# A change to a kernel

A Trainium2 kernel in Tile for eight cores. Each change is traced through the code before it is run; then its result is given, and at the end why.

## The reference

~~~python
import jax, jax.numpy as jnp
from jax import lax
import numpy as np
D_MODEL = 1024
BATCH = 1
SEQ = 512
DEPTH = 2
CHUNK = 128
SGU_GROUPS = 8
SGU_WIDTH = D_MODEL
SGU_GROUP_DIM = SGU_WIDTH // SGU_GROUPS
SB_HEADS = 8
SB_HEAD_DIM = 128
SB_WIDTH = SB_HEADS * SB_HEAD_DIM
Q_BLOCK = 128
D_FF = 4 * D_MODEL
CONV_WIDTH = 3
N_MOD = 6
EPS = 1e-6
IN_COLS = 2 * SGU_WIDTH + 3 * SB_WIDTH + 2 * D_MODEL
kernel_name = "hybrid_sgu_stickbreaking_convffn_trunk"
def _rmsnorm(x, g):
    xf = x.astype(jnp.float32)
    y = xf * lax.rsqrt(jnp.mean(xf * xf, axis=-1, keepdims=True) + EPS)
    return (y * g.astype(jnp.float32)).astype(x.dtype)
def _layernorm(x, g):
    xf = x.astype(jnp.float32)
    mu = jnp.mean(xf, axis=-1, keepdims=True)
    var = jnp.mean(jnp.square(xf - mu), axis=-1, keepdims=True)
    return ((xf - mu) * lax.rsqrt(var + EPS) * g.astype(jnp.float32)).astype(x.dtype)
def _modulate(h, shift, scale):
    return h * (1.0 + scale[:, None, :]) + shift[:, None, :]
def _chunked_sgu(u, v, g_sgu, w_spatial, b_spatial):
    b, s, _ = v.shape
    vn = _layernorm(v, g_sgu)
    vc = vn.reshape(b, s // CHUNK, CHUNK, SGU_GROUPS, SGU_GROUP_DIM)
    causal = jnp.tril(jnp.ones((CHUNK, CHUNK), dtype=bool))
    w_masked = jnp.where(causal[None], w_spatial, 0.0).astype(v.dtype)
    f = jnp.einsum('gts,bcsgd->bctgd', w_masked, vc)
    f = f + jnp.transpose(b_spatial, (1, 0)).astype(v.dtype)[None, None, :, :, None]
    return u * f.reshape(b, s, SGU_WIDTH)
def _stick_breaking_attention(q, k, v):
    b, h, s, dh = q.shape
    nb = s // Q_BLOCK
    scale = SB_HEAD_DIM ** -0.5
    qf = q.astype(jnp.float32) * scale
    kf = k.astype(jnp.float32)
    vf = v.astype(jnp.float32)
    outs = []
    for i in range(nb):
        kv_len = (i + 1) * Q_BLOCK
        qb = qf[:, :, i * Q_BLOCK:kv_len]
        z = jnp.einsum('bhqd,bhkd->bhqk', qb, kf[:, :, :kv_len])
        q_pos = i * Q_BLOCK + jnp.arange(Q_BLOCK)
        mask = jnp.arange(kv_len)[None, :] < q_pos[:, None]
        log_1m_beta = jnp.where(mask, jax.nn.log_sigmoid(-z), 0.0)
        suffix = lax.cumsum(log_1m_beta, axis=3, reverse=True)
        attn = jnp.exp(jnp.where(mask, z + suffix, -jnp.inf))
        outs.append(jnp.einsum('bhqk,bhkd->bhqd', attn, vf[:, :, :kv_len]))
    out = jnp.concatenate(outs, axis=2)
    out = jnp.transpose(out, (0, 2, 1, 3)).reshape(b, s, h * dh)
    return out.astype(v.dtype)
def _token_mixer(h, w_in, g_sgu, w_spatial, b_spatial, w_a_out, w_b_out, w_o):
    b, s, _ = h.shape
    proj = h @ w_in
    split_at = np.cumsum([SGU_WIDTH, SGU_WIDTH, SB_WIDTH, SB_WIDTH, SB_WIDTH, D_MODEL])
    u_a, v_a, q_b, k_b, v_b, gate_a, gate_b = jnp.split(proj, split_at, axis=-1)
    y_a = _chunked_sgu(jax.nn.gelu(u_a, approximate=False), jax.nn.gelu(v_a, approximate=False),
                       g_sgu, w_spatial, b_spatial) @ w_a_out
    to_heads = lambda t: jnp.transpose(t.reshape(b, s, SB_HEADS, SB_HEAD_DIM), (0, 2, 1, 3))
    y_b = _stick_breaking_attention(to_heads(q_b), to_heads(k_b), to_heads(v_b)) @ w_b_out
    merged = jax.nn.sigmoid(gate_a) * y_a + jax.nn.sigmoid(gate_b) * y_b
    return merged @ w_o
def _conv_ffn(h, w_up, conv_w, conv_b, w_down):
    s = h.shape[1]
    up = h @ w_up
    up_p = jnp.pad(up, ((0, 0), (CONV_WIDTH - 1, 0), (0, 0)))
    conv = conv_b[None, None, :]
    for kk in range(CONV_WIDTH):
        conv = conv + conv_w[kk][None, None, :] * up_p[:, kk:kk + s, :]
    a, bval = jnp.split(conv, 2, axis=-1)
    return (jax.nn.gelu(a, approximate=True) * bval) @ w_down
def setup_float32(seed: int = 0) -> dict:
    key = jax.random.key(0)
    ks = jax.random.split(key, 20)
    L, D = DEPTH, D_MODEL
    nrm = lambda k, shape, sc: jax.random.normal(k, shape, jnp.float32) * sc
    return {
        "x": nrm(ks[0], (BATCH, SEQ, D), 1.0),
        "c": nrm(ks[1], (BATCH, D), 1.0),
        "w_ada": nrm(ks[2], (L, D, N_MOD * D), 0.1 * D ** -0.5),
        "b_ada": nrm(ks[3], (L, N_MOD * D), 0.05),
        "g_pre_mix": 1.0 + nrm(ks[4], (L, D), 0.05),
        "g_post_mix": 1.0 + nrm(ks[5], (L, D), 0.05),
        "g_pre_ffn": 1.0 + nrm(ks[6], (L, D), 0.05),
        "g_post_ffn": 1.0 + nrm(ks[7], (L, D), 0.05),
        "w_in": nrm(ks[8], (L, D, IN_COLS), D ** -0.5),
        "g_sgu": 1.0 + nrm(ks[9], (L, SGU_WIDTH), 0.05),
        "w_spatial": nrm(ks[10], (L, SGU_GROUPS, CHUNK, CHUNK), CHUNK ** -0.5),
        "b_spatial": 1.0 + nrm(ks[11], (L, SGU_GROUPS, CHUNK), 0.1),
        "w_a_out": nrm(ks[12], (L, SGU_WIDTH, D), SGU_WIDTH ** -0.5),
        "w_b_out": nrm(ks[13], (L, SB_WIDTH, D), SB_WIDTH ** -0.5),
        "w_o": nrm(ks[14], (L, D, D), D ** -0.5),
        "w_up": nrm(ks[15], (L, D, 2 * D_FF), D ** -0.5),
        "conv_w": nrm(ks[16], (L, CONV_WIDTH, 2 * D_FF), CONV_WIDTH ** -0.5),
        "conv_b": nrm(ks[17], (L, 2 * D_FF), 0.02),
        "w_down": nrm(ks[18], (L, D_FF, D), D_FF ** -0.5),
    }
def reference_float32(x, c, w_ada, b_ada, g_pre_mix, g_post_mix, g_pre_ffn, g_post_ffn,
              w_in, g_sgu, w_spatial, b_spatial, w_a_out, w_b_out, w_o,
              w_up, conv_w, conv_b, w_down):
    c_act = jax.nn.silu(c)
    for l in range(DEPTH):
        mod = c_act @ w_ada[l] + b_ada[l]
        shift_m, scale_m, gate_m, shift_f, scale_f, gate_f = jnp.split(mod, N_MOD, axis=-1)
        h = _modulate(_rmsnorm(x, g_pre_mix[l]), shift_m, scale_m)
        y = _token_mixer(h, w_in[l], g_sgu[l], w_spatial[l], b_spatial[l],
                         w_a_out[l], w_b_out[l], w_o[l])
        x = x + (1.0 + gate_m)[:, None, :] * _rmsnorm(y, g_post_mix[l])
        h = _modulate(_rmsnorm(x, g_pre_ffn[l]), shift_f, scale_f)
        y = _conv_ffn(h, w_up[l], conv_w[l], conv_b[l], w_down[l])
        x = x + (1.0 + gate_f)[:, None, :] * _rmsnorm(y, g_post_ffn[l])
    return x
_drawn_inputs = setup_float32
def setup_float32(seed=0):
    import zlib
    import numpy as np
    out = dict(_drawn_inputs(seed))
    spreads = {}
    factors = {}
    for name, (base, spread) in spreads.items():
        noise = np.random.default_rng([zlib.crc32(name.encode()), seed]).standard_normal(out[name].shape)
        drawn = base * np.exp(spread * noise) if base else spread * noise
        out[name] = __import__('jax').numpy.asarray(drawn.astype(out[name].dtype))
    for name, factor in factors.items():
        out[name] = (out[name] * factor).astype(out[name].dtype)
    return out
def setup_inputs():
    return {k: jnp.asarray(v).astype(jnp.bfloat16) for k, v in setup_float32(0).items()}
def reference(**inputs):
    out = reference_float32(**{k: v.astype(jnp.float32) for k, v in inputs.items()})
    return jax.tree.map(lambda v: v.astype(jnp.bfloat16), out)
~~~

## The kernel

This version passes the check below. Parts that the changes do not touch are left out, as marked.

~~~python
from contextlib import ExitStack
from itertools import zip_longest
import numpy as np
import ml_dtypes
import concourse.bass as bass
from concourse import mybir
C3 = ("core_a", "core_b", "hbm")
AF = mybir.ActivationFunctionType
ALU = mybir.AluOpType
BF = mybir.dt.bfloat16
F32 = mybir.dt.float32
I32 = mybir.dt.int32
EPS = 1e-6
GROUPS = [list(range(8))]
NOSYNC = mybir.DependencyInfo(mybir.DependencyClass.NoSync, mybir.DependencyReason.DATA)
SYNC = mybir.DependencyInfo(mybir.DependencyClass.Sync, mybir.DependencyReason.DATA)
def input_shard_spec():
    return {
        "w_a_out": (None, None, C3),
        "w_b_out": (None, None, C3),
        "w_o": (None, C3, None),
        "w_down": (None, C3, None),
        "w_spatial": (None, C3, None, None),
        "b_spatial": (None, C3, None),
        "g_sgu": (None, C3),
    }
# ... lines 27 to 37 left out
    hi = np.float32(ml_dtypes.bfloat16(EPS))
# ... lines 39 to 43 left out
def kernel(tc, ins, outs):
    nc = tc.nc
    pid = nc.sync.partition_id()
    V, S, P, T = nc.vector, nc.scalar, nc.gpsimd, nc.tensor
# ... lines 48 to 54 left out
    ):
        loads, depth, gate = [], [6], []
        def ld(out, in_):
            d = nc.sync.dma_start(out=out, in_=in_)
            if len(loads) >= depth[0]:
                tc.add_manual_dep(d.ins, loads[-depth[0]].ins.name, SYNC, reason="load depth")
            if gate:
                tc.add_manual_dep(d.ins, gate.pop().ins.name, SYNC, reason="load gate")
            loads.append(d)
            return d
        gathered = {n + str(l): xp.tile([128, 8, nt], F32, name=f"e_{n}{l}")
                    for l in range(2) for n, nt in (("a0", 2), ("a1", 4))}
        hmix, hffn, ufa, ata = ([xp.tile([128, 8, 256], BF, name=f"{n}{h}") for h in range(2)]
                                for n in ("hmix", "hffn", "ufa", "ata"))
        stall = [xp.tile([128, 8, 4], F32, name=f"sta{h}") for h in range(2)]
        rcm = [xp.tile([128, 2, 1024], BF, name=f"rcm{h}") for h in range(2)]
        landing = [*gathered.values(), *hmix, *hffn, *ufa, *ata, *stall, *rcm]
        cc = everything.enter_context(tc.collective(replica_groups=GROUPS, shared_outs=[t[:] for t in landing], sems=38))
        sems = iter(cc.sems)
        def exchange(out, in_, pattern, acquire, a2a=False, sizes=None):
            s = next(sems)
            inc = cc.remote_dma_broadcast_einops(out, in_, remote_sem=s, sizes=sizes, **{"rearrange" if a2a else "repeat": pattern})
            cc.wait_inc(s, inc, acquire=[acquire])
        ctab = nc.inline_tensor(_const_table(), name="ctab")
        cst = wp.tile([128, 128 * 9 + 80], BF, name="cst")
        crow = wp.tile([128, 8], BF, name="crow")
        ld(crow[:], ins["c"][0].rearrange("(p k) -> p k", k=8))
        ada0, ada1 = [None, None], [None, None]
        def load_ada0(l):
            ada0[l] = wp.tile([128, 8, 256], BF, name=f"ada0_{l}", tag="ada0")
            src = ins["w_ada"][l, :, 0:2048].rearrange("(p k) (r c) -> p k r c", k=8, r=8)
            ld(ada0[l][:], src[:, :, bass.ds(pid, 1), :].rearrange("p k r c -> p k (r c)"))
        def load_ada1(l):
            ada1[l] = wp.tile([128, 8, 512], BF, name=f"ada1_{l}", tag="ada1")
            src = ins["w_ada"][l, :, 2048:6144].rearrange("(p k) (r c) -> p k r c", k=8, r=8)
            for k in range(0, 8, 2):
                ld(ada1[l][:, k:k + 2], src[:, k:k + 2, bass.ds(pid, 1), :].rearrange("p k r c -> p k (r c)"))
        load_ada0(0)
        x0 = wp.tile([32, 2, 1024], BF, name="x0")
# ... lines 94 to 100 left out
        rows = wp.tile([64, 128], BF, name="rows")
        rows2 = wp.tile([128, 128], BF, name="rows2")
        cvr = wp.tile([16, 512], BF, name="cvr")
        wsp = wp.tile([128, 2, 128], BF, name="wsp")
        bsp = wp.tile([128, 2, 128], BF, name="bsp")
# ... lines 106 to 109 left out
        kon = wp.tile([128, 2], F32, name="kon")
# ... lines 111 to 114 left out
        win = [wp.tile([128, 8, 7, 128], BF, name=f"win{l}", tag=f"win{l}") for l in range(2)]
        wao = [wp.tile([128, 8, 128], BF, name=f"wao{l}") for l in range(2)]
        wbo = [wp.tile([128, 8, 128], BF, name=f"wbo{l}") for l in range(2)]
        woo = [wp.tile([128, 1024], BF, name=f"woo{l}") for l in range(2)]
        wup = [wp.tile([128, 8, 2, 512], BF, name="wup0"), None]
        wdn = [wp.tile([128, 4, 1024], BF, name=f"wdn{l}") for l in range(2)]
        def load_win(l, pieces):
            v = ins["w_in"][l].rearrange("(k p) (s r c) -> p k s r c", p=128, s=7, r=8)
            for s, k0, k1 in pieces:
                ld(win[l][:, k0:k1, s], v[:, k0:k1, s, bass.ds(pid, 1), :].rearrange("p k r c -> p k (r c)"))
        def load_mix(l):
            for w, nm in ((wao, "w_a_out"), (wbo, "w_b_out")):
                for k in (slice(0, 4), slice(4, 8)):
                    ld(w[l][:, k], ins[nm][l].rearrange("(k p) n -> p k n", p=128)[:, k])
            ld(woo[l][:], ins["w_o"][l])
        def load_ffn(l):
            if l == 1:
                wup[1] = wp.tile([128, 8, 2, 512], BF, name="wup1", tag="win0")
            v = ins["w_up"][l].rearrange("(k p) (s r c) -> p k s r c", p=128, s=2, r=8)
            for k in range(0, 8, 2):
                for s in range(2):
                    ld(wup[l][:, k:k + 2, s], v[:, k:k + 2, s, bass.ds(pid, 1), :].rearrange("p k r c -> p k (r c)"))
        def load_down(l):
            for j in range(4):
                ld(wdn[l][:, j:j + 1], ins["w_down"][l].rearrange("(j p) n -> p j n", p=128)[:, j:j + 1])
        depth[0] = 3
        rT = wp.tile([128, 64], F32, name="rT")
        rT2 = wp.tile([128, 98], F32, name="rT2")
        cvT = wp.tile([128, 16, 4], F32, name="cvT")
        wst = wp.tile([128, 2, 128], BF, name="wst")
        def small_first():
            pr2 = psm.tile([128, 98], F32, name="pr2", tag="ps")
            T.matmul(pr2[:], rows2[0:98, :], cst[0:98, 0:98], start=True, stop=True)
            S.activation(rT2[:], pr2[:], AF.Copy)
            pr = psm.tile([128, 64], F32, name="pr", tag="ps")
            T.matmul(pr[:], rows[:], cst[0:64, 0:64], start=True, stop=True)
            S.activation(rT[:], pr[:], AF.Copy)
        def small_wsp():
            pw = psm.tile([128, 2, 128], F32, name="pw", tag="ps")
            for l in range(2):
                T.matmul(pw[:, l], wsp[:, l], ident, start=True, stop=True)
            V.tensor_tensor(wst[:], pw[:], lower.unsqueeze(1).broadcast_to([128, 2, 128]), ALU.mult)
        def small_conv():
            pc = psm.tile([128, 4, 16], F32, name="pc", tag="ps")
            for j in range(4):
                T.matmul(pc[:, j], cvr[:, j * 128:j * 128 + 128], cst[0:16, 0:16], start=True, stop=True)
            V.tensor_copy(cvT[:], pc[:].rearrange("p j i -> p i j"))
        def gvec(v, l):
            return rT[:, (v * 2 + l) * 8:(v * 2 + l) * 8 + 8]
        def convw(l, kk):
            o = (l * 3 + kk) * 2
            return cvT[:, o:o + 2].rearrange("p s j -> p (s j)")
        def convb(l):
            return cvT[:, 12 + 2 * l:14 + 2 * l].rearrange("p s j -> p (s j)")
        cth = wp.tile([128, 8], F32, name="cth")
        S.activation(cth[:], crow[:], AF.Tanh, scale=0.5)
        csg = wp.tile([128, 8], F32, name="csg")
        V.tensor_scalar(csg[:], cth[:], 0.5, 0.5, ALU.mult, ALU.add)
        cact = wp.tile([128, 8], BF, name="cact")
        V.tensor_tensor(cact[:], csg[:], crow[:], ALU.mult)
        raw, started = {}, []
        def ada_send(l, piece):
            w, nt = (ada0[l], 2) if piece == 0 else (ada1[l], 4)
            name = f"a{piece}{l}"
            ps = psm.tile([128, nt], F32, name="ps_" + name, tag="ps")
# ... lines 180 to 183 left out
            mine = xp.tile([128, nt], F32, name="m_" + name)
# ... lines 185 to 188 left out
        mixA, mixB, mixG, ffnA, ffnB, ffnG = ([None, None] for _ in range(6))
        def scale_of(l, raw, off, v, name, E):
            t1 = wp.tile([128, 8], F32, name=name)
            E.tensor_tensor(t1[:], raw, rT2[:, l * 48 + off:l * 48 + off + 8], ALU.add)
            E.tensor_scalar(t1[:], t1[:], 1.0, None, ALU.add)
            E.tensor_tensor(t1[:], t1[:], gvec(v, l), ALU.mult)
            return t1
        def shift_of(l, raw, off, name, E):
            t1 = wp.tile([128, 8], F32, name=name)
            E.tensor_tensor(t1[:], raw, rT2[:, l * 48 + off:l * 48 + off + 8], ALU.add)
            return t1
        def ada_first(l, E=P):
            e = raw[l, 0]
            mixB[l] = shift_of(l, e[:, 0:8], 0, f"mixB{l}", E)
            mixA[l] = scale_of(l, e[:, 8:16], 8, 0, f"mixA{l}", E)
        def ada_second(l, E=P):
            e = raw[l, 1]
            mixG[l] = scale_of(l, e[:, 0:8], 16, 1, f"mixG{l}", E)
            ffnB[l] = shift_of(l, e[:, 8:16], 24, f"ffnB{l}", E)
            ffnA[l] = scale_of(l, e[:, 16:24], 32, 2, f"ffnA{l}", E)
            ffnG[l] = scale_of(l, e[:, 24:32], 40, 3, f"ffnG{l}", E)
        xT = [wp.tile([128, 8, 2, 16], F32, name=f"xT{h}") for h in range(2)]
# ... lines 211 to 214 left out
        px = [psm.tile([128, 8, 32], F32, name="px", tag="ps") for h in range(2)]
# ... lines 216 to 218 left out
        def rsqrt_ops(v, n, tag):
            y = wk.tile([128, n], F32, name="ry" + tag, tag="ry" + tag)
            a = wk.tile([128, n], F32, name="ra" + tag, tag="ra" + tag)
            q = wk.tile([128, n], F32, name="rq" + tag, tag="rq" + tag)
# ... lines 223 to 231 left out
        def interleave(*lists):
            for ops in zip_longest(*lists):
                for op in ops:
                    if op is not None:
                        op()
        def rsqrt(v, n, tag):
            y, ops = rsqrt_ops(v, n, tag)
            interleave(ops)
            return y
        def square(src):
            sq = wk.tile([128, 8, 32], BF, name="sq", tag="sq")
            S.activation(sq[:].rearrange("p k (c t) -> p k c t", c=2), src, AF.Square)
            return sq
        def mean_sq(sq):
            ps = psm.tile([128, 32], F32, name="pms", tag="ps")
            for k in range(8):
                T.matmul(ps[:], oned, sq[:, k], start=k == 0, stop=False)
            T.matmul(ps[:], epsb, neg1[0:2, 0:32], start=False, stop=True)
            return ps
        def bk(vec):
            return vec[:].unsqueeze(2).broadcast_to([128, 8, 32])
        def bt(r):
            return r[:].unsqueeze(1).broadcast_to([128, 8, 32])
        def flat(t):
            return t[:].rearrange("p k c t -> p k (c t)")
        foldf = wp.tile([128, 128], F32, name="foldf")
        P.tensor_copy(foldf[:], fold)
        hsend = [xp.tile([128, 8, 32], BF, name=f"hs{h}") for h in range(2)]
        stin = [xp.tile([128, 4], F32, name=f"sti{h}") for h in range(2)]
        ufs = [xp.tile([128, 256], BF, name=f"ufs{h}") for h in range(2)]
        ats = [xp.tile([128, 256], BF, name=f"ats{h}") for h in range(2)]
        pts = [xp.tile([128, 2, 1024], BF, name=f"pts{h}") for h in range(2)]
        kT = [wp.tile([128, 512], BF, name=f"kT{l}") for l in range(2)]
        vb = [wp.tile([128, 4, 128], BF, name=f"vb{l}") for l in range(2)]
        halo = [wp.tile([128, 8, 2], F32, name=f"halo{l}") for l in range(2)]
        def section(w, h, out):
            for k in range(8):
                T.matmul(out, w(k), hmix[h][:, k], start=k == 0, stop=k == 7)
        table = ["gelu_and_others"]
        def use_table(name):
            if table[0] != name:
                table[0] = name
                S.preload_act_table_set(name)
        GELU, LNEXP, GELU_T = "gelu_and_others", "natural_log_exp_and_others", "gelu_apprx_tanh_and_others"
        taps = [wp.tile([128, 256], F32, name=f"tap{i}") for i in range(4)]
        for t in taps:
            P.memset(t[:, 0:1], 0.0)
        class Half:
            def __init__(self, l, h):
                self.l, self.h, self.ups, self.cv = l, h, {}, {}
            def ag(self, dst, src, pattern):
                out = dst[:].rearrange("p k (r t) -> p k r t", r=8) if "k" in pattern else dst[:]
                exchange(out, src[:], pattern, dst[:])
            def a2a(self, dst, src):
                exchange(dst[:], src[:], "R (S t) c f -> S (R t) c f", dst[:], a2a=True)
            def N0(self):
                h = self.h
                self.sq = square(px[h][:].rearrange("p k (t c) -> p k c t", c=2))
                r = rsqrt(mean_sq(self.sq), 32, "n")
                self.xa = wk.tile([128, 8, 32], F32, name="xa", tag="xa")
                V.tensor_tensor(self.xa[:].rearrange("p k (c t) -> p k c t", c=2), px[h][:].rearrange("p k (t c) -> p k c t", c=2),
                                r[:].rearrange("p (c t) -> p c t", c=2).unsqueeze(1).broadcast_to([128, 8, 2, 16]), ALU.mult)
            def N01(self):
                S.activation(xT[self.h][:], px[self.h][:].rearrange("p k (t c) -> p k c t", c=2), AF.Copy)
            def N00(self):
                self.times(bk(mixA[0]), mixB[0], hmix)
            def times(self, factor, B, dst):
                h, xa = self.h, self.xa
                V.tensor_tensor(xa[:], xa[:], factor, ALU.mult)
                self.sent = V.tensor_tensor(hsend[h][:].rearrange("p k (t c) -> p k c t", c=2),
                                xa[:].rearrange("p k (c t) -> p k c t", c=2),
                                B[:].unsqueeze(2).unsqueeze(3).broadcast_to([128, 8, 2, 16]), ALU.add)
                self.ag(dst[h], hsend[h], "R p k t -> S p k R t")
            def newton_ops(self):
                self.r, ops = rsqrt_ops(self.ms, 32, "n")
                return ops
            def newton(self):
                interleave(self.newton_ops())
            def N1(self):
                self.ms = mean_sq(self.sq)
            def N2n(self):
                self.newton()
            def N2t(self):
                self.times(bt(self.r), mixB[self.l], hmix)
            def WvP(self):
                self.Wv0()
                self.Wv1()
            def Wv0(self):
                self.pv = []
                self.Wvc(0)
            def Wv1(self):
                self.Wvc(1)
            def Wvc(self, c):
                h, W = self.h, win[self.l]
                pv = psm.tile([128, 2, 128], F32, name="pv", tag="ps")
                for k in range(8):
                    T.matmul(pv[:], hmix[h][:, k, c * 128:c * 128 + 128], W[:, k, 1:5:3], start=k == 0, stop=k == 7)
                self.pv.append(pv)
            def WvE(self):
                l, h = self.l, self.h
                use_table(GELU)
                vg = self.vg = wk.tile([128, 2, 128], F32, name="vg", tag="vg")
                jk = wk.tile([128, 128], BF, name="jk", tag="jk", bufs=1)
                for c in range(2):
                    pv = self.pv[c]
                    S.activation(vg[:, c], pv[:, 0], AF.Gelu, accum_out=stin[h][:, 2 * c:2 * c + 1])
                    V.tensor_copy(vb[l][:, 2 * h + c], pv[:, 1])
                    V.scalar_tensor_tensor(jk[:], vg[:, c], 1.0, vg[:, c], ALU.mult, ALU.mult,
                                           accum_out=stin[h][:, 2 * c + 1:2 * c + 2])
                self.ag(stall[h], stin[h], "R p f -> S p R f")
            def WuP(self):
                W = win[self.l]
                self.pu = psm.tile([128, 256], F32, name="pu", tag="ps")
                section(lambda k: W[:, k, 0], self.h, self.pu[:])
            def WuE(self):
                use_table(GELU)
                ug = self.ug = wk.tile([128, 256], BF, name="ug", tag="ug")
                S.activation(ug[:], self.pu[:], AF.Gelu)
            def WgP(self, g):
                W = win[self.l]
                if g == 0:
                    self.pg = []
                self.pg.append(psm.tile([128, 256], F32, name="pg", tag="ps"))
                section(lambda k: W[:, k, 5 + g], self.h, self.pg[g][:])
            def WgE(self):
                if table[0] != GELU_T:
                    use_table(GELU)
                th = self.th = wk.tile([128, 2, 256], F32, name="th", tag="th")
                for g in range(2):
                    S.activation(th[:, g], self.pg[g][:], AF.Tanh, scale=0.5)
            def Wg0(self):
                self.WgP(0)
            def Wg1(self):
                self.WgP(1)
            def Wv(self):
                self.WvP()
                self.WvE()
            def Wu(self):
                self.WuP()
                self.WuE()
            def Wg(self):
                self.WgP(0)
                self.WgP(1)
                self.WgE()
            def Wq(self):
                W = win[self.l]
                pq = psm.tile([128, 256], F32, name="pq", tag="ps")
                qT = self.qT = wk.tile([128, 256], BF, name="qT", tag="qT")
                section(lambda k: W[:, k, 2], self.h, pq[:])
                S.activation(qT[:], pq[:], AF.Copy, scale=128.0 ** -0.5)
            def Wk(self):
                l, W, h = self.l, win[self.l], self.h
                pk = psm.tile([128, 256], F32, name="pk", tag="ps")
                section(lambda k: W[:, k, 3], h, pk[:])
                S.activation(kT[l][:, 256 * h:256 * h + 256], pk[:], AF.Copy)
            def Wqk(self):
                self.Wq()
                self.Wk()
            def LNa_ops(self):
                h = self.h
                ss = wk.tile([128, 2, 2], F32, name="ss", tag="ss")
                mu = self.mu = wk.tile([128, 2], F32, name="mu", tag="mu")
                m2 = wk.tile([128, 2], F32, name="m2", tag="m2")
                var = wk.tile([128, 2], F32, name="var", tag="var")
                rs = self.rs = wk.tile([128, 2], F32, name="rs", tag="rs")
# ... lines 397 to 404 left out
                ]
            def LNa(self):
                interleave(self.LNa_ops())
            def LNb(self):
                vg, mu, rs = self.vg, self.mu, self.rs
                vn = self.vn = wk.tile([128, 2, 128], BF, name="vn", tag="vn")
                for c in range(2):
                    V.tensor_scalar(vn[:, c], vg[:, c], mu[:, c:c + 1], rs[:, c:c + 1], ALU.subtract, ALU.mult)
            def LNf(self):
                l, h, vn = self.l, self.h, self.vn
                pf = psm.tile([128, 2, 128], F32, name="pf", tag="ps")
                for c in range(2):
                    T.matmul(pf[:, c], vn[:, c], wst[:, l], start=True, stop=True)
                ff = wk.tile([128, 2, 128], BF, name="ff", tag="ff")
                V.scalar_tensor_tensor(ff[:], pf[:], rT2[:, 96 + l:97 + l],
                                       bsp[:, l].unsqueeze(1).broadcast_to([128, 2, 128]), ALU.mult, ALU.add)
                V.tensor_tensor(ufs[h][:], ff[:].rearrange("p a b -> p (a b)"), self.ug[:], ALU.mult)
                self.ag(ufa[h], ufs[h], "R p f -> S p R f")
            def Z1(self):
                l, h = self.l, self.h
                nb = self.nb = 2 * h + 2
                groups = self.groups = [[0, 1]] if h == 0 else [[0, 1], [2, 3]]
                qlo = self.qlo = {j: max(0, (j - 2 * h) * 128) for j in range(nb)}
                slot = self.slot = {}
                for gi, g in enumerate(groups):
                    off = 0
                    for j in g:
                        slot[j] = (gi, off, 256 - qlo[j])
                        off += 256 - qlo[j]
                self.pz, self.spl = {}, {}
                order = list(reversed(list(enumerate(groups))))
                for gi, g in order:
                    n = sum(slot[j][2] for j in g)
                    z = self.pz[gi] = psm.tile([128, n], F32, name=f"z{gi}", tag="ps")
                    for j in g:
                        _, o, w = slot[j]
                        T.matmul(z[:, o:o + w], kT[l][:, j * 128:j * 128 + 128], self.qT[:, qlo[j]:256],
                                 start=j == g[0], stop=False, skip_group_check=True)
                self.order = order
            def Z1m(self):
                self.zc = {}
                for gi, g in self.order:
                    zc = self.zc[gi] = wk.tile([128, sum(self.slot[j][2] for j in g)], F32, name="zc", tag=f"zc{gi}")
                    V.tensor_scalar(zc[:], self.pz[gi][:], 30.0, None, ALU.min)
            def Z1e(self):
                use_table(LNEXP)
                for gi, g in self.order:
                    zc = self.zc[gi]
                    S.activation(zc[:], zc[:], AF.Exp)
                    S.activation(zc[:], zc[:], AF.Ln, bias=1.0)
            def Z1xg(self, i):
                h, slot = self.h, self.slot
                gi, g = self.order[i]
                sp = self.spl[gi] = wk.tile([128, sum(slot[j][2] for j in g)], BF, name="sp", tag=f"sp{gi}")
                V.tensor_tensor(sp[:], self.zc[gi][:], self.pz[gi][:], ALU.max)
                for j in g:
                    if j >= 2 * h:
                        o = slot[j][1]
                        V.tensor_tensor(sp[:, o:o + 128], sp[:, o:o + 128], m01, ALU.mult)
            def Z1x(self):
                for i in range(len(self.order)):
                    self.Z1xg(i)
            def Z1x0(self):
                self.Z1xg(0)
            def Z1x1(self):
                self.Z1xg(1)
            def Z2(self):
                h, nb, slot, qlo, spl = self.h, self.nb, self.slot, self.qlo, self.spl
                use_table(LNEXP)
                self.att = {}
                for gi, g in reversed(list(enumerate(self.groups))):
                    n = sum(slot[j][2] for j in g)
                    z = self.pz[gi]
                    for j in reversed(g):
                        if j >= 2 * h:
# ... lines 480 to 489 left out
                    at = self.att[gi] = wk.tile([128, n], BF, name="at", tag=f"at{gi}")
                    S.activation(at[:], z[:], AF.Exp)
            def Z3(self):
                l, h, nb, slot, qlo = self.l, self.h, self.nb, self.slot, self.qlo
                pav = psm.tile([128, 256], F32, name="pav", tag="ps")
                for j in range(nb):
                    gi, o, w = slot[j]
                    T.matmul(pav[:, qlo[j]:256], vb[l][:, j], self.att[gi][:, o:o + w],
                             start=j == 0, stop=j == nb - 1, skip_group_check=True)
                S.activation(ats[h][:], pav[:], AF.Copy)
                self.ag(ata[h], ats[h], "R p f -> S p R f")
            def Yg(self, g, w, act):
                py = psm.tile([128, 256], F32, name="py", tag="ps")
                for r in range(8):
                    T.matmul(py[:], w[:, r], act[:, r], start=r == 0, stop=r == 7)
                V.scalar_tensor_tensor(self.th[:, g], self.th[:, g], 1.0, py[:], ALU.add, ALU.mult)
            def Y0(self):
                self.Yg(0, wao[self.l], ufa[self.h])
            def Y1(self):
                self.Yg(1, wbo[self.l], ata[self.h])
                mg = self.mg = wk.tile([128, 256], BF, name="mg", tag="mg")
                V.tensor_tensor(mg[:], self.th[:, 0], self.th[:, 1], ALU.add)
            def Y(self):
                self.Y0()
                self.Y1()
            def evac(self, pps, scale, on_act):
                h = self.h
                for i, pp in enumerate(pps):
                    o = pts[h][:, i // 2, (i % 2) * 512:(i % 2) * 512 + 512]
                    if i in on_act:
                        S.activation(o, pp[:], AF.Copy, scale=scale)
                    else:
                        V.tensor_scalar(o, pp[:], scale, None, ALU.mult)
                self.a2a(rcm[h], pts[h])
            def WO(self):
                mgv = self.mg[:].rearrange("p (i c) -> p c i", c=2)
                pps = [psm.tile([128, 512], F32, name="pp", tag="ps") for _ in range(4)]
                for i, pp in enumerate(pps):
                    n = i % 2
                    T.matmul(pp[:], mgv[:, i // 2], woo[self.l][:, n * 512:n * 512 + 512], start=True, stop=True)
                self.evac(pps, 0.5, (0, 2))
            def R0(self, recv, G, late=False):
                yp = psm.tile([128, 8, 2, 16], F32, name="yp", tag="ps")
                for k in range(8):
                    for c in range(2):
                        self.last_sum = T.matmul(yp[:, k, c], recv[:, c, k * 128:k * 128 + 128], s16, start=True, stop=True)
                self.sqy = square(yp[:])
                self.yp, self.G = yp, G
                if not late:
                    self.R0g()
            def R0g(self):
                yg = self.yg = wk.tile([128, 8, 32], F32, name="yg", tag="yg")
                V.tensor_tensor(yg[:], flat(self.yp), bk(self.G), ALU.mult)
            def R1p(self):
                self.ms = mean_sq(self.sqy)
            def R1x(self, out=None):
                h, yg = self.h, self.yg
                V.tensor_tensor(yg[:], yg[:], bt(self.r), ALU.mult)
                x = flat(xT[h])
                if out is None:
                    V.tensor_tensor(x, x, yg[:], ALU.add)
                else:
                    V.tensor_tensor(out[:], x, yg[:], ALU.add)
            def R1s(self, A, to):
                h = self.h
                to.sq = square(xT[h][:])
                to.xa = wk.tile([128, 8, 32], F32, name="xa", tag="xa")
                P.tensor_tensor(to.xa[:], flat(xT[h]), bk(A), ALU.mult)
            def M0(self):
                self.R0(rcm[self.h], mixG[self.l])
            def M0l(self):
                self.R0(rcm[self.h], mixG[self.l], True)
            def M1p(self):
                self.R1p()
            def M1n(self):
                self.newton()
            def M1x(self):
                self.R1x()
            def M1s(self):
                self.R1s(ffnA[self.l], self)
            def M2p(self):
                self.ms = mean_sq(self.sq)
            def M2n(self):
                self.newton()
            def M2t(self):
                self.times(bt(self.r), ffnB[self.l], hffn)
            def corr0(self):
                l = self.l
                corr = self.corr = wk.tile([128, 8, 2], F32, name="corr", tag="corr")
                cw = wk.tile([128, 8], F32, name="cw", tag="cw")
                V.tensor_tensor(corr[:, :, 1], convw(l, 0), halo[l][:, :, 1], ALU.mult)
                V.tensor_tensor(cw[:], convw(l, 1), halo[l][:, :, 1], ALU.mult)
                V.tensor_tensor(corr[:, :, 0], convw(l, 0), halo[l][:, :, 0], ALU.mult)
                V.tensor_tensor(corr[:, :, 0], corr[:, :, 0], cw[:], ALU.add)
            def up(self, j, s):
                l, h = self.l, self.h
                i = s * 4 + j
                pu = psm.tile([128, 256], F32, name="pup", tag="ps")
                for k in range(8):
                    self.last_up = T.matmul(pu[:], wup[l][:, k, s, j * 128:j * 128 + 128], hffn[h][:, k], start=k == 0, stop=k == 7)
                return pu, i, convw(l, 0)[:, i:i + 1], convw(l, 1)[:, i:i + 1], convw(l, 2)[:, i:i + 1], convb(l)[:, i:i + 1]
            def UaP(self, j):
                self.ups[j, 0] = self.up(j, 0)
            def UbP(self, j):
                self.ups[j, 1] = self.up(j, 1)
            def seam(self, i, y, u):
                if self.h == 0:
                    V.tensor_copy(halo[self.l][:, i], u[:, 254:256])
                else:
                    V.tensor_tensor(y[:, 0:2], y[:, 0:2], self.corr[:, i], ALU.add)
            def conv_act(self, j, s):
                u, i, w0, w1, w2, wb = self.ups.pop((j, s))
                y = wk.tile([128, 256], F32, name=f"cy{s}", tag=f"cy{s}")
                S.activation(y[:], u[:], AF.Identity, bias=wb, scale=w2)
                t1 = taps[2 * s + j % 2]
                S.activation(t1[:, 1:256], u[:, 0:255], AF.Copy, scale=w1)
                self.cv[j, s] = u, i, w0, y, t1
            def conv_vec(self, j, s):
                u, i, w0, y, t1 = self.cv.pop((j, s))
                V.scalar_tensor_tensor(y[:, 2:256], u[:, 0:254], w0, y[:, 2:256], ALU.mult, ALU.add)
                self.seam(i, y, u)
                z = y if s == 0 else wk.tile([128, 256], BF, name="cz", tag="cz")
                P.tensor_tensor(z[:], y[:], t1[:], ALU.add)
                return z
            def UaA(self, j):
                use_table(GELU_T)
                if j == 0:
                    self.act = wk.tile([128, 4, 256], BF, name="act", tag="act")
                    if self.h == 1:
                        self.corr0()
                self.conv_act(j, 0)
            def UaV(self, j):
                self.za = self.conv_vec(j, 0)
            def UbA(self, j):
                use_table(GELU_T)
                self.conv_act(j, 1)
            def UbV(self, j):
                self.zb, self.zg, self.j = self.conv_vec(j, 1), self.za, j
            def Ug(self):
                ga = self.ga = wk.tile([128, 256], BF, name="ga", tag="ga")
                S.activation(ga[:], self.zg[:], AF.Gelu_apprx_tanh)
            def Um(self):
                V.tensor_tensor(self.act[:, self.j], self.ga[:], self.zb[:], ALU.mult)
            def down(self, j):
                av = self.act[:].rearrange("p j (i c) -> p j c i", c=2)
                for i, pp in enumerate(self.pps):
                    n = i % 2
                    T.matmul(pp[:], av[:, j, i // 2], wdn[self.l][:, j, n * 512:n * 512 + 512], start=j == 0, stop=j == 3)
            def D0(self):
                self.pps = [psm.tile([128, 512], F32, name="pp", tag="ps") for _ in range(4)]
                for j in range(3):
                    self.down(j)
            def D1(self):
                self.down(3)
                self.evac(self.pps, 1.0, (0, 2))
            def F0(self):
                self.R0(rcm[self.h], ffnG[self.l])
            def F0l(self):
                self.R0(rcm[self.h], ffnG[self.l], True)
            def F1p(self):
                self.R1p()
            def F1n(self):
                self.newton()
            def F1x(self):
                if self.l == 1:
                    self.xo = wk.tile([128, 8, 32], BF, name="xo", tag="xo")
                    self.R1x(self.xo)
                else:
                    self.R1x()
            def F1s(self):
                self.R1s(mixA[1], a2 if self.h == 0 else b2)
            def in_rows(self, src, name, tag):
                hi = wk.tile([128, 8, 32], BF, name="hi", tag="vn")
                lo = wk.tile([128, 8, 32], BF, name="lo", tag="vn")
                split = lambda t: t[:].rearrange("p k (t c) -> p k t c", c=2)
                P.tensor_copy(split(hi), src)
                P.tensor_tensor(split(lo), src, split(hi), ALU.subtract)
                ps = psm.tile([128, 2, 128], F32, name="prow", tag="ps")
                for k in range(8):
                    o = ps[32 * (k // 2):32 * (k // 2) + 32, k % 2]
                    T.matmul(o, hi[:, k], ident, start=True, stop=False, skip_group_check=True)
                    T.matmul(o, lo[:, k], ident, start=False, stop=True, skip_group_check=True)
                rows = wk.tile([128, 256], F32, name=name, tag=tag)
                S.activation(rows[:], ps[:].rearrange("p a b -> p (a b)"), AF.Copy)
                return rows
            def Xr(self):
                self.xrow = self.in_rows(xT[self.h][:].rearrange("p k c t -> p k t c"), "xrow", "xa")
            def Gr(self):
                a2.grow = b2.grow = self.in_rows(ffnG[1][:].unsqueeze(2).unsqueeze(3).broadcast_to([128, 8, 16, 2]), "grow", "vg")
            def G0c(self, c):
                if c == 0:
                    self.yp = psm.tile([128, 256], F32, name="ypr", tag="ps")
                for g in range(4):
                    T.matmul(self.yp[32 * g:32 * g + 32, :], pick[c], rcm[self.h][:, c, g * 256:g * 256 + 256],
                             start=c == 0, stop=c == 1, skip_group_check=True)
            def G0s(self):
                junk = wk.tile([128, 256], BF, name="junk", tag="sq")
                self.ss = wk.tile([128, 1], F32, name="ssr", tag="ssr")
                S.activation(junk[:], self.yp[:], AF.Square, accum_out=self.ss[:])
                self.yg = wk.tile([128, 256], F32, name="ygr", tag="yg")
                V.tensor_tensor(self.yg[:], self.yp[:], self.grow[:], ALU.mult)
            def G0(self):
                self.G0c(0)
                self.G0c(1)
                self.G0s()
            def G1(self):
                ms = self.ms = psm.tile([128, 1], F32, name="msr", tag="ps")
                T.matmul(ms[:], epsb, neg1[0:2, 0:1], start=True, stop=False)
                T.matmul(ms[:], foldf[:], self.ss[:], start=False, stop=True)
            def G2(self):
                h = self.h
                r = rsqrt(self.ms, 1, "r")
                o = hsend[h][:].rearrange("p k t -> p (k t)")
                V.scalar_tensor_tensor(o, self.yg[:], r[:, 0:1], self.xrow[:], ALU.mult, ALU.add)
                v = outs[0][0, 256 * h:256 * h + 256, :].rearrange("(r j) (g f) -> g j r f", r=8, g=4)
                for i in range(0, 128, 64):
                    every = hffn[h][i:i + 64]
                    exchange(every, o[i:i + 64], "R p f -> S p R f", every)
                for g in range(4):
                    (nc.sync if h == 0 or g < 2 else nc.scalar).dma_start(out=v[g], in_=hffn[h][32 * g:32 * g + 32])
            def E0(self):
                h = self.h
                self.down(3)
                for c in range(2):
                    o = pts[h][:, c]
                    S.activation(o[:, 0:512], self.pps[2 * c][:], AF.Copy)
                    V.tensor_copy(o[:, 512:1024], self.pps[2 * c + 1][:])
                    exchange(rcm[h][:, c], o, "R (S t) f -> S (R t) f", rcm[h][:, c], a2a=True)
        a, b = Half(0, 0), Half(0, 1)
        a2, b2 = Half(1, 0), Half(1, 1)
        def step(half, name):
            if name[0] == "U" and name[-1].isdigit():
                for part in (name[2:-1] or "PE").replace("E", "AV"):
                    getattr(half, name[:2] + part)(int(name[-1]))
            else:
                getattr(half, name)()
        def run(steps, la, lb):
            for st in steps.split():
                if "+" in st:
                    halves = {"a": la, "b": lb, "A": a2, "B": b2}
                    interleave(*(getattr(halves[part[0]], {"F1n": "newton", "M1n": "newton", "M2n": "newton", "N2n": "newton"}.get(
                        part[2:], part[2:]) + "_ops")() for part in st.split("+")))
                    continue
                who, name = st.split(".")
                if who in "ab":
                    step(la if who == "a" else lb, name)
                elif who in "AB":
                    step(a2 if who == "A" else b2, name)
                else:
                    extra[name]()
# ... lines 740 to 752 left out
        def loads2():
            gate.append(b2.sent)
            load_down(1)
        def loads1():
            depth[0] = 2
            gate.append(b.last_sum)
            load_ada0(1)
            load_ada1(1)
            load_win(1, [(s, k, k + 4) for s in (1, 4, 0, 5, 6, 2, 3) for k in (0, 4)])
            load_mix(1)
        def warm(n=5):
            t = psm.tile([128, 512], F32, name="warm", tag="ps")
            for _ in range(n):
                T.matmul(t[:], ident, cst[:, 0:512], start=True, stop=True)
        extra = {
            "small": small_first,
            "ada0f": lambda: ada_first(0, V),
            "wsp": small_wsp,
            "gelu": lambda: use_table(GELU),
            "nle": lambda: use_table(LNEXP),
            "apx": lambda: use_table(GELU_T),
            "ada0s": lambda: ada_send(0, 1),
            "ada0d": lambda: ada_second(0),
            "conv": small_conv,
            "loads0": loads0,
            "loads1": loads1,
            "loads2": loads2,
            "warm": warm,
            "warm6": lambda: warm(6),
            "ffn1": lambda: load_ffn(1),
            "ada1s": lambda: (ada_send(1, 0), ada_send(1, 1)),
            "ada1d0": lambda: ada_first(1),
            "ada1d1": lambda: ada_second(1),
        }
        up_m = ("a.Ua0 a.UbP0 a.UaP1 a.UbE0 a.UaA1 b.M0l a.UbP1 a.Ug b.M1p x.loads1 x.ffn1 a.UaV1 a.Um b.R0g a.UbA1 a.UaP2 b.M1n a.UbP2 a.UbV1 a.UaA2 a.Ug b.M1x b.M1s a.UaV2 a.Um "
                "a.UbA2 b.M2p a.UaP3 a.UbV2 b.M2n a.UbP3 a.UaA3 a.Ug b.M2t a.UaV3 a.Um a.UbE3 a.Ug a.D0 a.Um a.D1 ")
        run("a.N0 x.small x.warm6 a.N01 b.N01 x.ada0f a.N00 x.loads0 b.N0 b.N00 x.wsp x.warm a.Wv a.Wu a.LNa a.Wq b.Wv0 a.Wk b.Wv1 b.WvE a.LNb a.LNf x.nle a.Z1 a.Z1m a.Z1e a.Z1x b.LNa b.WuP a.Wg0 a.Z2 a.Wg1 a.Z3 x.gelu a.WgE b.WuE b.LNb a.Y0 b.LNf b.Wq x.nle b.Wk a.Y1 b.Z1 x.ada0s a.WO "
            "b.Z1m b.Z1e b.Wg0 x.ada0d b.Wg1 b.Z1x0 a.M0l a.M1p b.Z1x1 b.Z2 a.M1n a.R0g a.M1x a.M1s b.Z3 x.apx b.WgE a.M2p a.M2n a.M2t b.Y0 x.conv x.warm b.Y1 b.WO "
            + up_m +
            "x.ada1s x.ada1d0 b.Ua0 b.UbP0 b.UaP1 b.UbE0 b.UaA1 a.F0l b.UbP1 b.Ug a.F1p b.UaV1 b.Um a.R0g b.UbA1 b.UaP2 a.F1n b.UbP2 b.UbV1 b.UaA2 b.Ug a.F1x a.F1s b.UaV2 b.Um "
            "b.UbA2 A.N1 b.UaP3 b.UbV2 A.N2n b.UbP3 b.UaA3 b.Ug A.N2t b.UaV3 b.Um b.UbE3 b.Ug b.D0 b.Um x.gelu b.D1", a, b)
        run("A.Wv A.Wu b.F0 b.F1p x.nle A.Wq A.Wk b.F1n+A.LNa A.Z1 b.F1x b.F1s A.Z1m B.N1 A.Wg0 A.Z1e A.LNb B.N2n B.N2t x.loads2 A.Z1x A.LNf A.Wg1 x.warm A.Z2 A.Z3 x.gelu A.WgE x.ada1d1 "
            "B.Wv0 B.Wv1 B.WvE B.WuP B.WuE A.Y0 A.Y1 x.nle B.Wq A.WO B.LNa B.Wk B.LNb B.Z1 B.Z1m B.Z1e A.M0l B.Z1x0 B.Z1x1 A.M1p A.R0g A.M1n B.Z2 B.Wg0 A.M1x A.M1s B.LNf B.Z3 B.Wg1 x.apx B.WgE A.M2p A.M2n A.M2t B.Y0 x.warm B.Y1 B.WO "
            + up_m.replace("a.", "A.").replace("b.", "B.").replace("x.loads1 x.ffn1 ", "A.Gr ").replace("A.D1 ", "A.D1 A.Xr B.Xr ") +
            "B.Ua0 B.UbP0 B.UaP1 B.UbE0 B.UaA1 B.UbP1 B.Ug A.G0 B.UaV1 B.Um B.UbA1 A.G1 B.UaP2 A.G2 B.UbP2 B.UbV1 B.UaA2 B.Ug B.UaV2 B.Um "
            "B.UbA2 B.UaP3 B.UbV2 B.UbP3 B.UaA3 B.Ug B.UaV3 B.Um B.UbE3 B.Ug B.D0 B.Um B.E0 B.G0 B.G1 B.G2", a, b)
~~~

## The check

Each version is built for the chip and then run in the instruction-level simulator with its race detector on. The run must end, and the outputs must be finite and agree with the reference within bounds. A version can fail by a data race, a semaphore race, a deadlock, NaN or inf, wrong values, a read of memory that it has not written, or a refusal by the build. The simulator fills memory that was never written with NaN and refuses most reads of bytes that still belong to an earlier tile. Tile gives a tile its slot at its first write; tiles of one tag take their slots in the order in which the code first writes them, while other ready work may be reordered; a deadlock over slots is found when the kernel is built.

## Change 1, to the kernel above

~~~diff
--- before.py
+++ after.py
@@ -446,12 +446,18 @@
                 for gi, g in self.order:
                     zc = self.zc[gi] = wk.tile([128, sum(self.slot[j][2] for j in g)], F32, name="zc", tag=f"zc{gi}")
                     V.tensor_scalar(zc[:], self.pz[gi][:], 30.0, None, ALU.min)
+            def Z1eg(self, i):
+                use_table(LNEXP)
+                zc = self.zc[self.order[i][0]]
+                S.activation(zc[:], zc[:], AF.Exp)
+                S.activation(zc[:], zc[:], AF.Ln, bias=1.0)
             def Z1e(self):
-                use_table(LNEXP)
-                for gi, g in self.order:
-                    zc = self.zc[gi]
-                    S.activation(zc[:], zc[:], AF.Exp)
-                    S.activation(zc[:], zc[:], AF.Ln, bias=1.0)
+                for i in range(len(self.order)):
+                    self.Z1eg(i)
+            def Z1e0(self):
+                self.Z1eg(0)
+            def Z1e1(self):
+                self.Z1eg(1)
             def Z1xg(self, i):
                 h, slot = self.h, self.slot
                 gi, g = self.order[i]
@@ -592,24 +598,31 @@
                 self.ups[j, 0] = self.up(j, 0)
             def UbP(self, j):
                 self.ups[j, 1] = self.up(j, 1)
-            def seam(self, i, y, u):
-                if self.h == 0:
-                    V.tensor_copy(halo[self.l][:, i], u[:, 254:256])
-                else:
-                    V.tensor_tensor(y[:, 0:2], y[:, 0:2], self.corr[:, i], ALU.add)
             def conv_act(self, j, s):
                 u, i, w0, w1, w2, wb = self.ups.pop((j, s))
                 y = wk.tile([128, 256], F32, name=f"cy{s}", tag=f"cy{s}")
                 S.activation(y[:], u[:], AF.Identity, bias=wb, scale=w2)
-                t1 = taps[2 * s + j % 2]
-                S.activation(t1[:, 1:256], u[:, 0:255], AF.Copy, scale=w1)
-                self.cv[j, s] = u, i, w0, y, t1
+                t1 = None
+                if s == 0 or j < 2:
+                    t1 = taps[2 * s + j % 2]
+                    S.activation(t1[:, 1:256], u[:, 0:255], AF.Copy, scale=w1)
+                self.cv[j, s] = u, i, w0, w1, y, t1
             def conv_vec(self, j, s):
-                u, i, w0, y, t1 = self.cv.pop((j, s))
-                V.scalar_tensor_tensor(y[:, 2:256], u[:, 0:254], w0, y[:, 2:256], ALU.mult, ALU.add)
-                self.seam(i, y, u)
+                u, i, w0, w1, y, t1 = self.cv.pop((j, s))
                 z = y if s == 0 else wk.tile([128, 256], BF, name="cz", tag="cz")
-                P.tensor_tensor(z[:], y[:], t1[:], ALU.add)
+                o = y
+                if t1 is None:
+                    V.scalar_tensor_tensor(y[:, 1:256], u[:, 0:255], w1, y[:, 1:256], ALU.mult, ALU.add)
+                    o = z
+                V.scalar_tensor_tensor(o[:, 2:256], u[:, 0:254], w0, y[:, 2:256], ALU.mult, ALU.add)
+                if self.h == 0:
+                    V.tensor_copy(halo[self.l][:, i], u[:, 254:256])
+                    if o is not y:
+                        V.tensor_copy(o[:, 0:2], y[:, 0:2])
+                else:
+                    V.tensor_tensor(o[:, 0:2], y[:, 0:2], self.corr[:, i], ALU.add)
+                if t1 is not None:
+                    P.tensor_tensor(z[:], y[:], t1[:], ALU.add)
                 return z
             def UaA(self, j):
                 use_table(GELU_T)
@@ -658,12 +671,15 @@
                     self.R1x()
             def F1s(self):
                 self.R1s(mixA[1], a2 if self.h == 0 else b2)
-            def in_rows(self, src, name, tag):
-                hi = wk.tile([128, 8, 32], BF, name="hi", tag="vn")
-                lo = wk.tile([128, 8, 32], BF, name="lo", tag="vn")
-                split = lambda t: t[:].rearrange("p k (t c) -> p k t c", c=2)
-                P.tensor_copy(split(hi), src)
-                P.tensor_tensor(split(lo), src, split(hi), ALU.subtract)
+            def split(self, src, tag):
+                hi = wk.tile([128, 8, 32], BF, name="hi", tag=tag)
+                lo = wk.tile([128, 8, 32], BF, name="lo", tag=tag)
+                v = lambda t: t[:].rearrange("p k (t c) -> p k t c", c=2)
+                P.tensor_copy(v(hi), src)
+                P.tensor_tensor(v(lo), src, v(hi), ALU.subtract)
+                self.parts = hi, lo
+            def in_rows(self, name, tag):
+                hi, lo = self.parts
                 ps = psm.tile([128, 2, 128], F32, name="prow", tag="ps")
                 for k in range(8):
                     o = ps[32 * (k // 2):32 * (k // 2) + 32, k % 2]
@@ -672,10 +688,14 @@
                 rows = wk.tile([128, 256], F32, name=name, tag=tag)
                 S.activation(rows[:], ps[:].rearrange("p a b -> p (a b)"), AF.Copy)
                 return rows
-            def Xr(self):
-                self.xrow = self.in_rows(xT[self.h][:].rearrange("p k c t -> p k t c"), "xrow", "xa")
-            def Gr(self):
-                a2.grow = b2.grow = self.in_rows(ffnG[1][:].unsqueeze(2).unsqueeze(3).broadcast_to([128, 8, 16, 2]), "grow", "vg")
+            def Xh(self):
+                self.split(xT[self.h][:].rearrange("p k c t -> p k t c"), ("mg", "vn")[self.h])
+            def Xp(self):
+                self.xrow = self.in_rows("xrow", "th")
+            def Grh(self):
+                self.split(ffnG[1][:].unsqueeze(2).unsqueeze(3).broadcast_to([128, 8, 16, 2]), "vn")
+            def Grp(self):
+                a2.grow = b2.grow = self.in_rows("grow", "vg")
             def G0c(self, c):
                 if c == 0:
                     self.yp = psm.tile([128, 256], F32, name="ypr", tag="ps")
@@ -792,7 +812,7 @@
             "x.ada1s x.ada1d0 b.Ua0 b.UbP0 b.UaP1 b.UbE0 b.UaA1 a.F0l b.UbP1 b.Ug a.F1p b.UaV1 b.Um a.R0g b.UbA1 b.UaP2 a.F1n b.UbP2 b.UbV1 b.UaA2 b.Ug a.F1x a.F1s b.UaV2 b.Um "
             "b.UbA2 A.N1 b.UaP3 b.UbV2 A.N2n b.UbP3 b.UaA3 b.Ug A.N2t b.UaV3 b.Um b.UbE3 b.Ug b.D0 b.Um x.gelu b.D1", a, b)
         run("A.Wv A.Wu b.F0 b.F1p x.nle A.Wq A.Wk b.F1n+A.LNa A.Z1 b.F1x b.F1s A.Z1m B.N1 A.Wg0 A.Z1e A.LNb B.N2n B.N2t x.loads2 A.Z1x A.LNf A.Wg1 x.warm A.Z2 A.Z3 x.gelu A.WgE x.ada1d1 "
-            "B.Wv0 B.Wv1 B.WvE B.WuP B.WuE A.Y0 A.Y1 x.nle B.Wq A.WO B.LNa B.Wk B.LNb B.Z1 B.Z1m B.Z1e A.M0l B.Z1x0 B.Z1x1 A.M1p A.R0g A.M1n B.Z2 B.Wg0 A.M1x A.M1s B.LNf B.Z3 B.Wg1 x.apx B.WgE A.M2p A.M2n A.M2t B.Y0 x.warm B.Y1 B.WO "
-            + up_m.replace("a.", "A.").replace("b.", "B.").replace("x.loads1 x.ffn1 ", "A.Gr ").replace("A.D1 ", "A.D1 A.Xr B.Xr ") +
+            "B.Wv0 B.Wv1 B.WvE B.WuP B.WuE A.Y0 A.Y1 x.nle B.Wq B.LNa A.WO B.LNb B.Wk B.LNf B.Z1 B.Z1m B.Z1e0 A.M0l B.Z1x0 B.Z1e1 A.M1p A.R0g A.M1n A.M1x B.Z1x1 A.M1s B.Grh A.Xh B.Z2 B.Wg0 B.Z3 B.Wg1 x.apx B.WgE A.M2p A.M2n A.M2t B.Grp A.Xp B.Y0 x.warm B.Y1 B.WO "
+            + up_m.replace("a.", "A.").replace("b.", "B.").replace("x.loads1 x.ffn1 ", "").replace("B.M1s ", "B.M1s B.Xh ").replace("A.D0 ", "A.D0 B.Xp ") +
             "B.Ua0 B.UbP0 B.UaP1 B.UbE0 B.UaA1 B.UbP1 B.Ug A.G0 B.UaV1 B.Um B.UbA1 A.G1 B.UaP2 A.G2 B.UbP2 B.UbV1 B.UaA2 B.Ug B.UaV2 B.Um "
             "B.UbA2 B.UaP3 B.UbV2 B.UbP3 B.UaA3 B.Ug B.UaV3 B.Um B.UbE3 B.Ug B.D0 B.Um B.E0 B.G0 B.G1 B.G2", a, b)
~~~

### Trace

1. Hunks, in order.
   - Hunk 1: `Z1e` becomes a loop over a new `Z1eg(i)`, with `Z1e0` and `Z1e1`. It touches tiles `zc0`/`zc1` and the table state.
   - Hunk 2: `seam` is folded into `conv_vec`. For `s == 1`, `j >= 2` the ScalarE tap is dropped, and VectorE adds that tap into `y` and writes `z` (tag `cz`, BF) directly.
   - Hunk 3: `in_rows` is divided into `split` (GpSimd, tags `vn` or `mg`) and `in_rows` (matmuls, ScalarE copy).
   - Hunk 4: `Xr`/`Gr` become `Xh`/`Xp`/`Grh`/`Grp`; `xrow` moves from tag `xa` to tag `th`.
   - Hunk 5: the second step string is reordered, with three replacements in `up_m`.

2. Hunk 1. For B (h = 1), `order` is [(1,[2,3]), (0,[0,1])], so `Z1e0` handles `zc[1]` (384 columns) and `Z1e1` handles `zc[0]` (512). The new string reads `B.Z1m B.Z1e0 A.M0l B.Z1x0 B.Z1e1 ... B.Z1x1`.
   - Does `Z1x0` read a `zc` before its Ln? `Z1x0` uses `order[0]`, group 1, which `Z1e0` has finished; `Z1x1` uses group 0, after `Z1e1`. Both precede `B.Z2`, which needs both `spl` entries.
   - For h = 0 there is one group and the loop runs once, as before.
   - Table: `x.nle` sets LNEXP. No printed `use_table` lies between `Z1e0` and `Z1e1`; `A.M0l` brings only a Square, which also ran under this table in the old order. Closed.

3. Hunk 2, arithmetic. `conv_act` stores `u, i, w0, w1, y, t1` and `conv_vec` unpacks the same six.
   - s = 0, j = 0: `t1 = taps[0]`, `z = y = o`. VectorE adds the w0 tap on columns 2:256, the seam acts on `y`, and GpSimd adds `t1`. Unchanged.
   - s = 1, j = 1: `t1 = taps[3]`, `o = y`, and GpSimd writes `z`. Unchanged.
   - s = 1, j = 2 and 3: ScalarE writes `y = w2*u + b` on 0:256. VectorE then does `y[:, 1:256] += w1*u[:, 0:255]`, and `z[:, 2:256] = w0*u[:, 0:254] + y[:, 2:256]`.

4. Are columns 0:2 of `z` written? For h = 0, `o is not y`, so `V.tensor_copy(o[:, 0:2], y[:, 0:2])` writes them. For h = 1, `V.tensor_tensor(o[:, 0:2], y[:, 0:2], self.corr[:, i], ALU.add)` does.
   - Column 1 of `y` already has the w1 tap of `u[:, 0]`. `corr` adds w0·halo0 + w1·halo1 at column 0 and w0·halo1 at column 1, which are exactly the missing taps. `corr` is made in `UaA(0)`.
   - The halo copy `u[:, 254:256]` stays for every `i`. All 256 columns are written before `Um` reads `zb`.

5. Legality of the new instruction: inputs are `u` (PSUM), `y` (SBUF) and `w1`, a [128,1] F32 slice of `cvT`. The Trainium skill's PSUM page allows a VectorE instruction one tensor input from PSUM and says pointer scalars do not count; here there is one. The SBUF operands start at partition 0.
   - In place, `y[:, 1:256]` is read and written at the same addresses, with no offset between them. The write to BF `z` goes to SBUF, where narrow outputs are allowed.
   - VectorE read-after-write on `y` is a dependency that Tile tracks by tile access and turns into a semaphore.
   - Rounding to bf16 still happens once, at `z`.

6. Hunks 3 and 4, who writes `parts`? `B.Grh` sets `b2.parts`, `B.Grp` reads it, and only later does `B.Xh` (after `B.M1s`) overwrite it; `B.Xp` follows `A.D0`. `A.Xh` and `A.Xp` use `a2.parts`. No name is read before it is set.
   - Source values: `A.Xh` comes after `A.M1x`, the last printed write to `xT[0]`; `B.Xh` comes after `B.M1x`. `ffnG[1]` comes from `x.ada1d1`, earlier in the string.
   - GpSimd reads only SBUF here (`xT`, `ffnG`, `hi`), so its lack of PSUM access does not matter.

7. Slots of tag `vn`. `hi` and `lo` were live together under `vn` in the passing code, so the default depth of the `wk` pool is at least 2; take 2.
   - First writes: A's `vn`, B's `vn` (`B.LNb`), Grh `hi`, Grh `lo`, Xh `hi`, Xh `lo`.
   - `B.LNf` reads B's `vn` before `B.Grh`, since it was moved forward; had it stayed after `A.M1s`'s followers, `lo` would wait on it. Grh's pair is freed by `B.Grp`, ahead of `B.Xh`. Closed.

8. Slots of tag `mg`: A's `mg` (last read in `A.WO`), Xh `hi`, Xh `lo`, then B's `mg` in `B.Y1`. Does B's `mg` wait on something later? The pair's readers are in `A.Xp`, which precedes `B.Y0`. All three kinds hold 512 bytes per partition. No cycle.

9. Slots of tag `th`: A's `th` (last read in `A.Y1`), B's `th` (`B.WgE`), A's `xrow`, B's `xrow`.
   - `A.Xp` comes after `B.WgE`, so A's `xrow` takes A's freed slot while B's `th` is live. `B.Xp` comes after `B.Y1`, which frees B's `th`.
   - Both rows live until `G2`, and no `th` is made after them. 1024 bytes fit under the tag's 2048. `grow` in `vg` follows A's `vg`, whose reader `LNb` is done.

10. PSUM tag `ps`: does the new order hold too many tiles? From `B.Z1`, two z tiles are live. `A.M0l` adds `yp` (3) and `A.M1p` adds `ms` (4); `A.R0g` and `A.M1n` free them (2).
   - After `B.Z2` there are at most two (`pg`, then `pav` or the second `pg`). `B.Grp` and `A.Xp` hold one each. `B.Xp` comes with four `pps` open: five.
   - `A.D1`, in old and new alike, runs with those four. With eight banks of one tile each this fits; the pool's line is left out, but the passing order reaches similar counts: `b.M0l` and `b.M1p` stand among open `pup` tiles.

11. Hunk 5, the moved mixer steps. `B.LNf` needs `ug` (`B.WuE`), `vn` (`B.LNb`) and `wst`; all are earlier. `B.LNa` needs `stall[1]`, exchanged in `B.WvE`; the interior of `LNa_ops` is left out.
   - Exchange order is still `A.WO`, `B.LNf`, `B.Z3`, `A.M2t`, so each `next(sems)` keeps its place and the count does not change.
   - Can a peer's `ufa[1]` land before this core's layer-0 `b.Y0` has read it? `B.LNf` depends on `rs`, hence on the layer-1 `stall[1]` from every core, which comes through `WO`, FFN and `hmix` after `b.Y0`. Closed.
   - The replacement strings match: `x.loads1 x.ffn1 ` vanishes, and `B.M1s ` and `A.D0 ` each occur once.

12. Weighing. No fault is found. The riskiest new accesses are the three-way reuse of `mg` by `A.Xh`, closed by `A.Xp` standing before `B.Y1`, and the direct write of `z`, closed by the copy or add on `o[:, 0:2]`. What remains open is the left-out pool depths. The forecast is a pass.

Verdict before the run: it passes the check (chance of passing: 92 in 100).

### Result

The version passed the check.

## Why change 1 passed

A near version gave wrong values:

~~~text
AssertionError: relative error 9.981282e-01 > 2e-2
assert 0.9981282465478772 < 0.02
~~~

From that version to this one:

~~~diff
--- before.py
+++ after.py
@@ -813,5 +813,5 @@
             "b.UbA2 A.N1 b.UaP3 b.UbV2 A.N2n b.UbP3 b.UaA3 b.Ug A.N2t b.UaV3 b.Um b.UbE3 b.Ug b.D0 b.Um x.gelu b.D1", a, b)
         run("A.Wv A.Wu b.F0 b.F1p x.nle A.Wq A.Wk b.F1n+A.LNa A.Z1 b.F1x b.F1s A.Z1m B.N1 A.Wg0 A.Z1e A.LNb B.N2n B.N2t x.loads2 A.Z1x A.LNf A.Wg1 x.warm A.Z2 A.Z3 x.gelu A.WgE x.ada1d1 "
-            "B.Wv0 B.Wv1 B.WvE B.WuP B.WuE A.Y0 A.Y1 x.nle B.Wq B.LNa A.WO B.LNb B.Wk B.LNf B.Z1 B.Z1m B.Z1e0 A.M0l B.Z1x0 B.Z1e1 A.M1p A.R0g A.M1n A.M1x B.Z1x1 A.M1s A.Grh A.Xh B.Z2 B.Wg0 B.Z3 B.Wg1 x.apx B.WgE A.M2p A.M2n A.M2t A.Grp A.Xp B.Y0 x.warm B.Y1 B.WO "
+            "B.Wv0 B.Wv1 B.WvE B.WuP B.WuE A.Y0 A.Y1 x.nle B.Wq B.LNa A.WO B.LNb B.Wk B.LNf B.Z1 B.Z1m B.Z1e0 A.M0l B.Z1x0 B.Z1e1 A.M1p A.R0g A.M1n A.M1x B.Z1x1 A.M1s B.Grh A.Xh B.Z2 B.Wg0 B.Z3 B.Wg1 x.apx B.WgE A.M2p A.M2n A.M2t B.Grp A.Xp B.Y0 x.warm B.Y1 B.WO "
             + up_m.replace("a.", "A.").replace("b.", "B.").replace("x.loads1 x.ffn1 ", "").replace("B.M1s ", "B.M1s B.Xh ").replace("A.D0 ", "A.D0 B.Xp ") +
             "B.Ua0 B.UbP0 B.UaP1 B.UbE0 B.UaA1 B.UbP1 B.Ug A.G0 B.UaV1 B.Um B.UbA1 A.G1 B.UaP2 A.G2 B.UbP2 B.UbV1 B.UaA2 B.Ug B.UaV2 B.Um "
~~~

The split of `in_rows` is the weak place. The old `in_rows` made its pair and used it in one call; the new `split` leaves the pair in one attribute per half, `self.parts = hi, lo`, and `in_rows` takes whatever stands there (`hi, lo = self.parts`). Two pairs are open together: the gain `ffnG[1]` and A's `xT`.

In the order `B.Grh A.Xh ... B.Grp A.Xp` the gain sits in `b2.parts` and A's rows in `a2.parts`, and `B.Xh` overwrites the former only after `B.Grp`. `Grp` binds both `a2.grow` and `b2.grow` to the one tile that `in_rows` returns, so either half may carry the gain.

The near version differs only in `A.Grh` and `A.Grp`. There `A.Xh` replaces `a2.parts` before `A.Grp` reads it, so `grow` and A's `xrow` are both built from `xT[0]`. `G0s` then multiplies by x rows where the gain belongs, in both halves. This is finite, ordered and race-free, which fits the lone message `relative error 9.981282e-01 > 2e-2`.

The rule comes from the code: a Python attribute is bound while the program is traced, and Tile orders accesses to tiles, not the choice of tile.

On a chip. No chip run of this version is shown, and a pass in the simulator leaves that open.

The trace in hindsight. Step 6 decided it: "`B.Grh` sets `b2.parts`, `B.Grp` reads it, and only later does `B.Xh` ... overwrite it", with `a2.parts` kept for A. That is exactly what the near version breaks. Step 12, though, ranks the `mg` reuse and the direct write of `z` as riskiest and leaves out `parts`.

Recounted: groups of 384 and 512 columns, 512 bytes for each `mg` tile, 1024 of 2048 in `th`, and five PSUM tiles at `B.Xp` all agree. The pass settles the open doubt on pool depths for this build. Steps 7 to 10 rested on left-out pool lines, step 11 partly on `LNa_ops`.

To carry over. When a function is split into a producer and a consumer that pass tiles through an object's attribute, list every assignment and read of that attribute, per object, in the new step order, and check that no second producer comes between a pair.
